# A change to a kernel

A Trainium2 kernel in raw Bass. Each change is traced through the code before it is run; then its result is given, and at the end why.

## The inputs

From the reference program:

~~~python
D_MODEL = 1024
BATCH = 1
SEQ = 256
DEPTH = 2
N_A = DEPTH // 2
N_B = DEPTH - N_A
GLA_HEADS = 4
GLA_DK = (D_MODEL // 2) // GLA_HEADS
GLA_DV = D_MODEL // GLA_HEADS
GLA_GATE_RANK = 16
GLA_TAU = 16.0
GLA_CHUNK = 64
GLA_COLS = (GLA_HEADS * GLA_DK, GLA_HEADS * GLA_DK, GLA_HEADS * GLA_DV, GLA_HEADS * GLA_DV, GLA_GATE_RANK)
GLA_SPLITS = list(np.cumsum(GLA_COLS)[:-1].tolist())
GLA_IN = int(sum(GLA_COLS))
DIFF_HEADS = 8
DIFF_DH = 64
DIFF_VD = 2 * DIFF_DH
Q_BLOCK = 128
MLP_HIDDEN = 4 * D_MODEL
NORM_EPS = 1e-6
DEPTH_2 = 1
MEM_LEN = 256
EPS = 1e-6
NEG_INF = -1e30
CONV_DIM = D_MODEL
CONV_KERNEL = 31
SSD_INNER = 2 * D_MODEL
SSD_HEAD_DIM = 64
SSD_HEADS = SSD_INNER // SSD_HEAD_DIM
SSD_GROUPS = 4
SSD_STATE = 128
SSD_CONV = 4
SSD_CHUNK = 128
SSD_XBC = SSD_INNER + 2 * SSD_GROUPS * SSD_STATE
ATTN_HEADS = 16
ATTN_KV_HEADS = 4
ATTN_HEAD_DIM = 64
ATTN_DIM = ATTN_HEADS * ATTN_HEAD_DIM
ATTN_KV_DIM = ATTN_KV_HEADS * ATTN_HEAD_DIM
ATTN_WINDOW = 128
def setup_inputs(seed=0):
    out = dict(first_inputs(seed))
    for name, value in second_inputs(seed + 1).items():
        if name != "x":
            out[name + "_2"] = value
    return out
def setup_inputs(seed=0):
    import zlib
    import numpy as np
    out = dict(_drawn_inputs(seed))
    spreads = {}
    factors = {'a_head_norm': 4.422,
     'kv_norm': 6.182,
     'k_norm': 8.0,
     'b_norm': 8.0,
     'b_q_norm': 8.0,
     'b_lambda': 8.0,
     'b_head_norm': 7.392,
     'rel_table_2': 8.0,
     'norm_mix_2': 8.0,
     'gate_bias_2': 8.0,
     'conv_dw_b_2': 8.0,
     'conv_ln_g_2': 8.0,
     'conv_ln_b_2': 25.029,
     'ssd_conv_b_2': 8.0,
     'ssd_D_2': 64.0,
     'ssd_norm_g_2': 8.0,
     'attn_q_norm_2': 8.0,
     'attn_k_norm_2': 8.0,
     'attn_sinks_2': 33.061,
     'norm_xattn_2': 8.0,
     'norm_mem_2': 8.0,
     'xattn_q_norm_2': 8.0,
     'xattn_k_norm_2': 8.0,
     'norm_mlp_2': 6.603}
    for name, (base, spread) in spreads.items():
        noise = np.random.default_rng([zlib.crc32(name.encode()), seed]).standard_normal(out[name].shape)
        drawn = base * np.exp(spread * noise) if base else spread * noise
        out[name] = __import__('jax').numpy.asarray(drawn.astype(out[name].dtype))
    for name, factor in factors.items():
        out[name] = (out[name] * factor).astype(out[name].dtype)
    return out
~~~

## The kernel

This version passes the check below. Parts that the changes do not touch are left out, as marked.

~~~python
from contextlib import ExitStack
import numpy as np
import concourse.bass as bass
from concourse import mybir
F32 = mybir.dt.float32
F32R = mybir.dt.float32r
BF16 = mybir.dt.bfloat16
ALU = mybir.AluOpType
ACT = mybir.ActivationFunctionType
AX = mybir.AxisListType
P = 128
D = 1024
T = 256
KC = D // P
NT = T // P
EPS = 1e-6
NEG = -1e30
GLA_HEADS, GLA_RANK, GLA_TAU = 4, 16, 16.0
DIFF_HEADS, DIFF_DH = 8, 64
LAMBDA_INIT = 0.8 - 0.6 * float(np.exp(-0.3))
TAPS, SSD_TAPS = 31, 4
SSD_HEADS, SSD_GROUPS = 32, 4
SWA_HEADS, SWA_KV, SWA_DH = 16, 4, 64
SWA_PAIRS = SWA_HEADS // 2
X_HEADS = 4
HID_GROUPS = 4
BAND = 3 * P
def region():
    def xbc(g):
        return [("xbc", 4 * g + k) for k in range(4)] + [("xbc", 16 + g), ("xbc", 20 + g)]
    def zs(g):
        return [("z", 4 * g + k) for k in range(4)]
    x, z = xbc(0), zs(0)
    out = x[0:2] + z[0:1] + x[2:4] + z[1:2] + x[4:6] + z[2:4]
    for g in range(3):
        x, gates = xbc(g + 1), [("gate", KC * g + n) for n in range(KC)]
        out += x + gates + zs(g + 1)
    return out + [("k", 0), ("k", 1), ("v", 0), ("v", 1)] + [("q", n) for n in range(8)]
REGION = region()
R_LEAD, R_GROUP, R_END = 10, 18, 76
# ... lines 41 to 46 stand in the diff
         xd=(2, 3), sc=(4, 5, 9, 10), combine=(9, 13), norm=8),
    dict(cb=0, quad=(1, 3, 8, 12), turn=(2, 3), y=(6, 7, 13, 14), sums=(11, 17), exp=(1, 3, 11, 12), eb=(7, 14), squares=(9, 16),
         xd=(2, 3), sc=(4, 5, 12, 13), combine=(8, 15), norm=5),
)
LN_MEAN, LN_VAR = 1, 5
NORM_SLOTS = list(range(10, 20))
def taps_of(chunks):
    pairs = [chunks[i:i + 2] for i in range(0, len(chunks), 2)]
    return [(i, k) for pair in pairs for k in range(TAPS) for i in pair]
DVE_TAPS, POOL_TAPS = taps_of([6, 7]), taps_of([0, 1, 2, 3, 4, 5])
PAIR_ADDS = TAPS - 1
DOWN = [[(k, n) for k in (j // 2 * 2, j // 2 * 2 + 1) for n in range(j % 2 * 4, j % 2 * 4 + 4)] for j in range(4)]
DOWN += [[(k, n) for n in (2 * p, 2 * p + 1) for k in range(4, 8)] for p in range(4)]
DIFF_OUT = [[(k, n) for k in (j // 2 * 2, j // 2 * 2 + 1) for n in range(j % 2 * 4, j % 2 * 4 + 4)] for j in range(6)]
DIFF_OUT += [[(k, n) for p in pairs for k in (6, 7) for n in (2 * p, 2 * p + 1)] for pairs in ((0, 1), (2, 3))]
HN_K, HN_Q = 2 * DIFF_HEADS, 2 * DIFF_HEADS + 2
PRODUCTS = 3
POOL_SQUARES = 2 * (KC - 2) - 1
C_QK, C_GG, C_GV, C_GO, C_M0 = 0, 8, 16, 24, 32
C_DK, C_DVQ, C_DO, C_M1 = 96, 104, 120, 128
C_CONV, C_R, C_CO, C_Y0, C_Y1 = 192, 208, 284, 292, 300
C_XK, C_XV, C_YC, C_MIX, C_XQ, C_XO, C_M2 = 308, 316, 324, 332, 340, 348, 356
CHUNKS = 420
SLABS = CHUNKS // 2
XA_GLA, XA_MLP0, XA_DIFF, XA_MLP1, XA_MIX, XA_CONV, XA_Y1, XA_SWA, XA_XQ, XA_MLP2 = range(10)
XB_GLA, XB_MLP0, XB_DQ, XB_DO, XB_MLP1, XB_NORM, XB_Y0, XB_MEM, XB_MIX, XB_XO, XB_MLP2 = 0, 1, 5, 6, 7, 11, 12, 13, 14, 15, 16
RING = 4
AHEAD = 3
HI_SLOTS = 4
BANKS = 4
DIFF_BANK = 4
DVQ_AHEAD = 6
DIFF_OPERAND_AT = {8: 0, 9: 1, 10: 2, 11: 3, 12: 4, 14: 5}
DIFF_FILL_AT = {10: 0, 11: 1, 12: 2, 14: 3}
Q_AT = [i for i in range(2 * DIFF_HEADS) if i % 4 < 2]
SWA_BANK = 4
S_Y0, S_Y1, S_XK, S_XV, S_END = 8, 16, 24, 32, 40
S_GROUP3 = R_END - R_LEAD - 3 * R_GROUP
NORMED = [s for s in range(R_END) if REGION[s][0] in ("k", "q")]
S_STATS = 21
S_DUP = (5, 6)
# ... lines 88 to 94 left out
PARAMS = [
    ("a_norm", 8), ("a_head_norm", 2), ("kv_norm", 8), ("b_norm", 8), ("mlp_norm0", 8), ("mlp_norm1", 8),
    ("k_norm", 1), ("b_q_norm", 1), ("b_head_norm", 1), ("norm_mix", 8), ("conv_b", 8), ("ln_g", 8), ("ln_b", 8),
    ("conv_w", KC * TAPS), ("ssd_conv_b", 24), ("ssd_conv_w", 24 * SSD_TAPS), ("ssd_D", 16), ("ssd_norm", 16),
# ... lines 99 to 115 left out
def program(nc, w_d, par_d, con_d, gm_d, x_d, mem_d, band_d, out_d):
    ctx = ExitStack()
    with ctx:
        def sb(name, shape, dt=F32):
            return ctx.enter_context(nc.sbuf_tensor(name, shape, dt))
        def sem(name):
            return ctx.enter_context(nc.semaphore(name))
        raw = sb("raw", [P, RING, 2, D])
        w_hi = sb("w_hi", [P, HI_SLOTS, KC, P], F32R)
        w_lo = sb("w_lo", [P, HI_SLOTS, KC, P], BF16)
# ... lines 126 to 147 left out
        class XSet:
            def __init__(self, name):
# ... lines 150 to 152 left out
                self.hi_done, self.lo_done, self.bf_done = sem(name + "_hi_done"), sem(name + "_lo_done"), sem(name + "_bf_done")
# ... lines 154 to 223 left out
        s_bc = cut(2, T)
        s_z_at = cut.at
        s_z = cut(4, T)
        PADW = TAPS - 1 + T
        c_in_at = cut.at
        c_in = cut(KC, PADW)
        c_out = cut(KC, T)
        s_tmp = cut(2, T)
        s_prod = cut(2, T)
        temps_at = cut.at
        s_xd2 = cut(512)
        s_xd = cut(NT, 512)
        s_e_at = cut.at
        s_e = cut(2, 4 * P)
        s_sc = cut(2, 4 * P)
        s_cb = cut(3, P)
        s_off = cut(2, P)
        s_sq = cut(2, T)
        s_eb = rstd_mem[:].rearrange("p (a b) -> p a b", a=2)
        s_rg = sumsq
        c_tmp = Cut(s_e_at)(2, T)
        c_prod = (hn_rb, hn_sqb, s_prod)
        c_sq = (hn_sqb[:, 0], hn_sqb[:, 1], hn_rb[:, 0], hn_rb[:, 1], s_prod[:, 0], s_prod[:, 1], sqtmp[:], lnt[:, 0])
        w_k2, w_v, w_q = s_tmp, Cut(s_bc_at)(NT, 256), Cut(c_in_at)(8, T)
        cut = Cut(temps_at)
        w_kd = cut(SWA_KV, T)
        w_bias = cut(2, 2, T)
        w_p = cut(2, 2, T + 1)
        w_pt = cut(2, 2, T)
        w_st = cut(2, 8)
        x_rk = cut(2, T)
        w_o = c_out
        x_sq = Cut(s_z_at)(2, 2, T)
        x_mem = x_k = Cut(s_x_at)(KC, T)
        x_v = Cut(s_x_at + KC * T)(NT, D)
        x_q = Cut(gate_b_at)(KC, T)
        cut = Cut(gate_c_at)
        x_p = cut(2, 2, T)
        x_pt = cut(2, 2, T)
        x_st = Cut(0)(2, 8)
# ... lines 264 to 269 stand in the diff
        split_hi, split_lo = sem("split_hi"), sem("split_lo")
        par_done, con_done, mask_done, mem_in = [sem(n) for n in ("par_done", "con_done", "mask_done", "mem_in")]
        norm_in, in_done = sem("norm_in"), [sem("in_done0"), sem("in_done1")]
        set_done, bf_set, pad_set = sem("set_done"), sem("bf_set"), sem("pad_set")
        sq_step = sem("sq_step")
        stat_mm, ln_done, rstd_done = sem("stat_mm"), sem("ln_done"), sem("rstd_done")
        sq_done = sem("sq_done")
        hn_sq, hn_mm, hn_ln, hn_r, hn_out = [sem("hn_" + n) for n in ("sq", "mm", "ln", "r", "out")]
        out_done = sem("out_done")
        band_set, band_mm, band_out, band_in = sem("band_set"), sem("band_mm"), sem("band_out"), [sem("band_in0"), sem("band_in1")]
        dve_step = sem("dve_step")
        act_step = sem("act_step")
        ga = {n: sem("g_" + n) for n in ("z", "zs", "logit", "abs", "sp", "la", "d", "e", "qk", "s", "m", "silu",
                                         "c", "x", "o", "sq", "og", "n", "r", "on")}
        da = {n: sem("d_" + n) for n in ("s", "max", "p", "a", "t", "at", "o", "sq", "n", "r", "on", "lam", "lame", "half")}
        ca = {n: sem("c_" + n) for n in ("sig", "in", "tap", "prod", "add", "mean", "xc", "sq", "var", "r", "norm", "silu")}
        sa = {n: sem("s_" + n) for n in ("tap", "silu", "z", "dtf", "dts", "dt", "dtx", "dta", "dte", "da", "cs", "bias", "x", "xd", "cb", "cbs", "c", "e",
                                         "sc", "y", "yd", "sq", "n", "r", "on", "eb", "nx", "gb")}
        merged_done = sem("merged_done")
        gate_done = sem("gate_done")
        wa = {n: sem("w_" + n) for n in ("dup", "kd", "s", "ss", "max", "m", "p", "r", "t", "pt", "o", "out")}
        xa = {n: sem("x_" + n) for n in ("sq", "mm", "r", "out", "s", "max", "p", "n", "t", "pt", "o")}
        block = ctx.enter_context(nc.Block())
        def stat_rstd(bank=6):
            return ps[:, bank, 0:T]
        def stat_tok(bank=6):
            return ps[:, bank, T:T + NT]
        def down_sums(n):
            return ps[:, 4 + n // 2, n % 2 * T:(n % 2 + 1) * T]
        def down_pair(p):
            return ps[:, 4 + p, :].rearrange("p (n t) -> p n t", n=2)
        def gate_sums(n):
            return ps[:, n // 2, n % 2 * T:(n % 2 + 1) * T]
        def gate_pair(p):
            return ps[:, p, :].rearrange("p (n t) -> p n t", n=2)
        def diff_sums(n):
            return gate_sums(n)
        def gla_out(h):
            return ps[:, (2, 2, 4, 6)[h], :]
        def gla_sums(h):
# ... lines 310 to 325 left out
        def _(sp):
# ... lines 327 to 329 left out
            for s in range(RING):
                sp.dma_start(raw[:, s].rearrange("p a b -> p (a b)"), w_d[s]).then_inc(slab_in[s], 16)
# ... lines 332 to 337 left out
            def slab(s, i):
                sp.wait_ge(hi_done, 2 * (s - RING) + 2)
                sp.wait_ge(lo_done, 2 * (s - RING) + 2)
                sp.dma_start(raw[:, i].rearrange("p a b -> p (a b)"),
                             w_d[bass.ds(s, 1)].rearrange("o p a -> p (o a)")).then_inc(slab_in[i], 16)
            with sp.Fori(1, SLABS // RING) as r:
                for i in range(RING):
                    slab(RING * r + i, i)
            for s in range(SLABS // RING * RING, SLABS):
                slab(s, s % RING)
        @block.tensor
        def _(pe):
# ... lines 350 to 353 left out
            def chunk_hi(c, j, X, build, banks=BANKS):
                s, bank = j % HI_SLOTS, j % banks
                pe.wait_ge(hi_done, c + 1)
                if not isinstance(c, int) or c >= banks:
                    pe.wait_ge(bank_free, c - banks + 1)
                for k in range(KC):
                    if build is not None:
                        pe.wait_ge(X.lo_done, KC * build + k + 1)
                    mm(ps[:, bank, 0:T], w_hi[:, s, k], X.hi[:, k], start=k == 0, stop=False)
                    mm(ps[:, bank, 0:T], w_hi[:, s, k], X.lo[:, k], start=False, stop=False)
            def chunk_rest(c, j, X, build, banks=BANKS):
                s, bank = j % HI_SLOTS, j % banks
                pe.wait_ge(lo_done, c + 1)
                for k in range(KC):
                    if build is not None:
                        pe.wait_ge(X.bf_done, KC * build + k + 1)
                    last = mm(ps[:, bank, 0:T], w_lo[:, s, k], X.bf[:, k], start=False, stop=k == KC - 1)
                last.then_inc(gemm_done, 1)
            def opening_chunk(c, j, X, build, evicted):
                s, bank, late = j % HI_SLOTS, j % BANKS, (6, 7)
                to = ps[:, bank, 0:T]
                def products(ks):
                    for k in ks:
                        pe.wait_ge(X.lo_done, KC * build + k + 1)
                        mm(to, w_hi[:, s, k], X.hi[:, k], start=k == 0, stop=False)
                        mm(to, w_hi[:, s, k], X.lo[:, k], start=False, stop=False)
                def rests(ks):
                    for k in ks:
                        pe.wait_ge(X.bf_done, KC * build + k + 1)
                        last = mm(to, w_lo[:, s, k], X.bf[:, k], start=False, stop=k == KC - 1)
                    return last
                pe.wait_ge(hi_done, c + 1)
                pe.wait_ge(bank_free, evicted)
                products(range(6))
                pe.wait_ge(lo_done, c + 1)
# ... lines 389 to 391 left out
            def token_half(c, X, build, banks=BANKS):
                t = c % 2
                first, bank = c - t, c % banks
                s = slice(first % HI_SLOTS, first % HI_SLOTS + 2)
                at = slice(t * P, (t + 1) * P)
                pe.wait_ge(hi_done, first + 2)
                pe.wait_ge(lo_done, first + 2)
                pe.wait_ge(bank_free, c - banks + 1)
                if build is not None:
                    pe.wait_ge(X.bf_done, KC * build + KC)
                    pe.wait_ge(X.lo_done, KC * build + KC)
                to = ps[:, bank, 0:T].rearrange("p (s n) -> p s n", s=2)
                for k in range(KC):
                    mm(to, X.hi[:, k, at], w_hi[:, s, k], start=k == 0, stop=False)
                    mm(to, X.lo[:, k, at], w_hi[:, s, k], start=False, stop=False)
                for k in range(KC):
                    last = mm(to, X.bf[:, k, at], w_lo[:, s, k], start=False, stop=k == KC - 1)
# ... lines 409 to 412 left out
            def square_chunk(c, slot, j, X, build, sums, first, last):
                s, ready = slot % HI_SLOTS, {0: (0, 1), 2: (2, 3), 4: (4, 5, 6, 7)}.get(j, ())
                pe.wait_ge(hi_done, c + 1)
                for i, (k, n) in enumerate(DOWN[j]):
                    if k in ready and n == DOWN[j][0][1]:
                        pe.wait_ge(X.lo_done, KC * build + k + 1)
                    opens = first and k == 0 and n % 2 == 0
                    mm(sums(n), w_hi[:, s, i], X.hi[:, k], start=opens, stop=False)
                    mm(sums(n), w_hi[:, s, i], X.lo[:, k], start=False, stop=False)
                pe.wait_ge(lo_done, c + 1)
                for i, (k, n) in enumerate(DOWN[j]):
                    if k in ready and n == DOWN[j][0][1]:
                        pe.wait_ge(X.bf_done, KC * build + k + 1)
                    done = mm(sums(n), w_lo[:, s, i], X.bf[:, k], start=False, stop=last and (k, n) == DOWN[j][-1] and j >= 4)
# ... lines 427 to 591 left out
            def v_or_q(i):
# ... lines 593 to 598 left out
                if i - 1 in Q_AT:
                    head_sums(DIFF_HEADS + Q_AT.index(i - 1))
# ... lines 601 to 616 left out
            def out_squares(j):
                c, order = C_DO + j, DIFF_OUT[j]
                s = c % HI_SLOTS
                parts = [order] if j < 6 else [order[0:4], order[4:8]]
                pe.wait_ge(hi_done, c + 1)
                for i, part in enumerate(parts):
                    for a, (k, n) in enumerate(part, len(part) * i):
                        pe.wait_ge(XB.lo_done, KC * XB_DO + k + 1)
                        mm(diff_sums(n), w_hi[:, s, a], XB.hi[:, k], start=k == 0 and n % 2 == 0, stop=False)
                        mm(diff_sums(n), w_hi[:, s, a], XB.lo[:, k], start=False, stop=False)
                    pe.wait_ge(lo_done, c + 1)
                    for a, (k, n) in enumerate(part, len(part) * i):
                        pe.wait_ge(XB.bf_done, KC * XB_DO + k + 1)
                        last = mm(diff_sums(n), w_lo[:, s, a], XB.bf[:, k], start=False, stop=k == KC - 1 and n % 2 == 1)
# ... lines 631 to 680 left out
            chunk(C_CONV + 2, C_CONV + 2, XA, None)
            pe.wait_ge(sa["dts"], 1)
            for t in range(NT):
                last = nc.tensor.transpose(ps[:, 5, t * SSD_HEADS:(t + 1) * SSD_HEADS], dt_rows[:, t * P:(t + 1) * P],
                                           ident[0:SSD_HEADS, 0:SSD_HEADS])
            last.then_inc(sa["dt"], 1)
            chunks(C_CONV + 3, 5, XA, None)
            for c0 in (C_CONV + 8,):
                with pe.Fori(0, 1) as r:
                    for j in range(8):
                        chunk(c0 + 8 * r + j, c0 + j, XA, None)
            def region_chunk(s):
                c, bank = C_R + s, R_BANKS[s % 3]
                kind, n = REGION[s]
                tokens = kind == "v"
                first = c - n if tokens else c
                pe.wait_ge(hi_done, first + 2 if tokens else c + 1)
                if tokens:
                    pe.wait_ge(lo_done, first + 2)
                if s < 3:
                    pe.wait_ge(bank_free, C_CONV + (14, 14, 16)[s])
                else:
                    pe.wait_ge(freed[R_BANKS.index(bank)], s // 3)
                if tokens:
                    pair = slice(first % HI_SLOTS, first % HI_SLOTS + 2)
                    at = slice(n * P, (n + 1) * P)
                    to = ps[:, bank, 0:T].rearrange("p (s n) -> p s n", s=2)
                    for k in range(KC):
                        mm(to, XB.hi[:, k, at], w_hi[:, pair, k], start=k == 0, stop=False)
                        mm(to, XB.lo[:, k, at], w_hi[:, pair, k], start=False, stop=False)
                    for k in range(KC):
                        last = mm(to, XB.bf[:, k, at], w_lo[:, pair, k], start=False, stop=k == KC - 1)
                    if n == 0:
                        last.then_inc(token_done, 1)
                    else:
                        last.then_inc(gemm_done, 2)
                    return
                if s == 0:
                    pe.wait_ge(XB.lo_done, KC * XB_NORM + KC)
                    pe.wait_ge(XB.bf_done, KC * XB_NORM + KC)
# ... lines 721 to 727 stand in the diff
            da_m = s_small[:, 6]
            def running_sums():
                pe.wait_ge(sa["da"], 1)
                for t in range(NT):
                    at = slice(t * SSD_HEADS, (t + 1) * SSD_HEADS)
                    mm(ps[:, 4, 128 + t * SSD_HEADS:128 + (t + 1) * SSD_HEADS], upto_m, da_m[:, at], start=True, stop=True)
                last = mm(ps[:, 4, 256:256 + SSD_HEADS], ones[:], da_m[:, 0:SSD_HEADS], start=True, stop=True)
                last.then_inc(sa["cs"], 1)
            def ssd_cb(g):
                pe.wait_ge(sa["silu"], 6 * g + 6)
                if g:
                    pe.wait_ge(sa["e"], 4 * g)
                for i, (s, l) in enumerate(((0, 0), (1, 1), (0, 1))):
                    last = mm(ps[:, 5, i * P:(i + 1) * P], s_bc[:, 0, s * P:(s + 1) * P], s_bc[:, 1, l * P:(l + 1) * P], start=True, stop=True)
                last.then_inc(sa["cb"], 1)
            def ssd_turn(g, t):
                if t:
                    pe.wait_ge(sa["xd"], 3 * g + 1)
                elif g:
                    pe.wait_ge(sa["r"], g)
                else:
                    pe.wait_ge(sa["bias"], 1)
                for k in range(4):
                    last = nc.tensor.transpose(ps[:, 4, k * P:(k + 1) * P], s_x[:, 4 * g + k, t * P:(t + 1) * P], ident)
                last.then_inc(sa["x"], 1)
            def ssd_quad(g, q, t):
                n = (2 * g + q) * NT + t
                if q or t:
                    pe.wait_ge(sa["e"], n)
                else:
                    pe.wait_ge(sa["cbs"], g + 1)
                for i in range(4):
                    h = t * SSD_HEADS + 8 * g + 4 * q + i
                    mm(ps[:, 5, i * P:(i + 1) * P], da_m[:, h:h + 1].to_broadcast([P, P]), upto_m, start=i == 0, stop=False)
                last = mm(ps[:, 5, :].rearrange("p (h l) -> p h l", h=4), later_b[:], ident_b[:].unsqueeze(1).to_broadcast([P, 4, P]),
                          start=False, stop=True)
                last.then_inc(sa["c"], 1)
            def ssd_y(g, q, t):
                n = (2 * g + q) * NT + t
# ... lines 767 to 807 left out
            def norm_sums(i):
                if i in NORM_SLOTS:
                    k = NORM_SLOTS.index(i)
# ... lines 811 to 815 left out
            for s in range(R_END):
                g, i = (s - R_LEAD) // R_GROUP, (s - R_LEAD) % R_GROUP
# ... lines 818 to 821 left out
                if (g, i) == (3, LN_MEAN):
                    pe.wait_ge(ca["tap"], len(DVE_TAPS))
                    pe.wait_ge(ca["add"], len(POOL_TAPS) // 2 // TAPS * PAIR_ADDS)
# ... lines 825 to 846 left out
            def duplicate(pair):
                if pair == 0:
# ... lines 849 to 852 left out
                for g in range(2):
                    for i in range(2):
                        last = mm(ps[64 * i:64 * i + 64, 6, g * T:(g + 1) * T], ident[:, 64 * g:64 * g + 64], w_k2[:, pair], start=True, stop=True)
                last.then_inc(wa["dup"], 1)
            def s_chunk(m):
                ssd_step(3, S_GROUP3 + m)
                if m in S_DUP:
                    duplicate(S_DUP.index(m))
# ... lines 861 to 939 left out
            def x_values(h):
                pe.wait_ge(xa["pt"], h + 1)
                if h >= 2:
                    pe.wait_ge(XB.lo_done, KC * XB_XO + 2 * h - 2)
# ... lines 944 to 979 left out
        def _(act):
# ... lines 981 to 988 left out
            def cut_hi(c, j):
                if isinstance(c, int) and c >= CHUNKS:
                    return
                if j % 2 == 0:
                    if isinstance(c, int):
                        act.wait_ge(slab_in[j // 2 % RING], 16 * (c // 2 // RING + 1))
                    else:
                        act.wait_ge(slab_in[j // 2 % RING], 2 * (c - j % 8) + 16)
                if not isinstance(c, int) or c >= HI_SLOTS:
                    act.wait_ge(gemm_done, c - HI_SLOTS + 1)
                nc.scalar.copy(w_hi[:, j % HI_SLOTS].rearrange("p k n -> p (k n)"),
                               raw[:, j // 2 % RING, j % 2]).then_inc(hi_done, 1)
            def operand(X, build, k, src, gain=None):
                if gain is None:
                    nc.scalar.copy(X.hi[:, k], src).then_inc(X.hi_done, 1)
                    nc.scalar.copy(X.bf[:, k], src).then_inc(X.bf_done, 1)
                else:
                    A(X.hi[:, k], src, ACT.Copy, scale=gain).then_inc(X.hi_done, 1)
# ... lines 1007 to 1027 left out
            def residual(c0, X, build, gain):
                cut_hi(c0 + AHEAD, c0 + AHEAD)
                for n in range(8):
                    if n < 7:
                        cut_hi(c0 + n + 1 + AHEAD, c0 + n + 1 + AHEAD)
                    act.wait_ge(bank_free, c0 + n + 1)
                    operand(X, build, n, H[:, n], pcol(gain, n))
            def pair_operands(pair, c0, X, build, gain):
                act.wait_ge(bank_free, c0 + 2 * pair + 2)
                for n in (2 * pair, 2 * pair + 1):
                    A(X.hi[:, n], H[:, n], ACT.Copy, scale=pcol(gain, n)).then_inc(X.hi_done, 1)
                for n in (2 * pair, 2 * pair + 1):
                    A(X.bf[:, n], H[:, n], ACT.Copy, scale=pcol(gain, n)).then_inc(X.bf_done, 1)
            def mlp(c0, m, nu, stats_at, X, build, gain):
# ... lines 1042 to 1045 left out
                def group(g, first, last):
                    c = c0 + 16 * g
                    for j in range(8):
                        cut_hi(c + j + AHEAD, o + j + AHEAD)
# ... lines 1050 to 1053 left out
                    for j in range(8):
                        cut_hi(c + 8 + j + AHEAD, o + j + AHEAD)
# ... lines 1056 to 1067 left out
            for k in range(KC):
                act.wait_ge(in_done[k // 4], 16)
                A(XA.hi[:, k], H[:, k], ACT.Copy, scale=pcol("a_norm", k)).then_inc(XA.hi_done, 1)
# ... lines 1071 to 1080 left out
            for n in range(8):
                cut_hi(n + AHEAD, n + AHEAD)
# ... lines 1083 to 1114 left out
            def out_operand(h):
                act.wait_ge(ga["on"], h + 1)
                for half in range(2):
                    A(XB.hi[:, 2 * h + half], g_og[:, h % 2, half], ACT.Copy, scale=pcol("a_head_norm", half)).then_inc(XB.hi_done, 1)
                for half in range(2):
                    A(XB.bf[:, 2 * h + half], g_og[:, h % 2, half], ACT.Copy, scale=pcol("a_head_norm", half)).then_inc(XB.bf_done, 1)
            for u in range(2 * GLA_HEADS):
                for c in (8 + 2 * u, 9 + 2 * u):
                    cut_hi(c + AHEAD, c + AHEAD)
# ... lines 1124 to 1159 left out
            cut_hi(C_DK + AHEAD, C_DK + AHEAD)
            for n in range(9):
                if n < 7:
                    cut_hi(C_DK + n + 1 + AHEAD, C_DK + n + 1 + AHEAD)
                if n == 0:
                    rms(2, rstd, rtok)
                if n < 8:
                    A(XB.hi[:, n], H[:, n], ACT.Copy, scale=pcol("b_norm", n)).then_inc(XB.hi_done, 1)
# ... lines 1168 to 1176 left out
            def q_norm(i):
                if i - 1 in Q_AT:
                    h = Q_AT.index(i - 1)
                    head_sq(DIFF_HEADS + h, C_DVQ + i - 1, d_q[:, h])
                if i - 2 in Q_AT:
                    head_rstd(DIFF_HEADS + Q_AT.index(i - 2))
            def v_or_q(i):
                c = C_DVQ + i + AHEAD
# ... lines 1185 to 1228 left out
            for u in range(2 * DIFF_HEADS):
# ... lines 1230 to 1245 left out
                if u in DIFF_FILL_AT:
                    j = DIFF_FILL_AT[u]
                    cut_hi(C_DO + j + AHEAD, C_DO + j + AHEAD)
# ... lines 1249 to 1266 left out
            for n in range(2):
                cut_hi(C_CONV + n + AHEAD, C_CONV + n + AHEAD)
            rms(4, rstd)
            cut_hi(C_CONV + 2 + AHEAD, C_CONV + 2 + AHEAD)
# ... lines 1271 to 1276 left out
            def conv_products(n):
                for _ in range(n):
# ... lines 1279 to 1281 left out
                    w = pcol("conv_w", i * TAPS + k)
# ... lines 1283 to 1293 left out
            for n in range(16):
                if n > 2:
                    cut_hi(C_CONV + n + AHEAD, C_CONV + n + AHEAD)
# ... lines 1297 to 1305 left out
            def xbc_silu(n):
                evicted(REGION.index(("xbc", n)))
                x = s_x[:, n] if n < 16 else s_bc[:, (n - 16) // 4]
                A(x, x, ACT.Silu, bias=pcol("ssd_conv_b", n)).then_inc(sa["silu"], 1)
            def z_silu(n):
                s = REGION.index(("z", n))
                act.wait_ge(gemm_done, C_R + s + 1)
# ... lines 1313 to 1315 left out
            def gate_tanh(branch, n):
                if branch == 0 and n == 0:
                    act.wait_ge(sa["gb"], 1)
                evicted(REGION.index(("gate", KC * branch + n)))
# ... lines 1320 to 1388 left out
            def conv_operand(ks):
                act.wait_ge(gemm_done, C_R)
# ... lines 1391 to 1393 left out
            def norm_step(i):
                if i - 1 in NORM_SLOTS:
                    head_rstd(HN_K + NORM_SLOTS.index(i - 1))
                if i in NORM_SLOTS:
                    k = NORM_SLOTS.index(i)
# ... lines 1399 to 1401 left out
                    else:
                        act.wait_ge(bank_free, C_R + s + 1)
# ... lines 1404 to 1406 left out
            for s in range(R_END):
                cut_hi(C_R + s + AHEAD, C_R + s + AHEAD)
                g, i = (s - R_LEAD) // R_GROUP, (s - R_LEAD) % R_GROUP
# ... lines 1410 to 1417 left out
                if g < 3:
                    silu_step(g, i)
                    conv_products(PRODUCTS_AT[i])
# ... lines 1421 to 1454 left out
            def s_cast(m):
                cut_hi(C_CO + m + AHEAD, C_CO + m + AHEAD)
            def s_rest(m):
# ... lines 1458 to 1463 left out
                if m in S_DUP:
                    pair = S_DUP.index(m)
                    act.wait_ge(wa["dup"], pair + 1)
                    nc.scalar.copy(w_kd[:, 2 * pair:2 * pair + 2].rearrange("p a b -> p (a b)"), ps[:, 6, :]).then_inc(wa["kd"], 1)
# ... lines 1468 to 1480 left out
                if m in S_MEM:
                    k = S_MEM.index(m)
# ... lines 1483 to 1530 left out
            cut_hi(C_YC + AHEAD, C_YC + AHEAD)
            for n in range(KC):
                if n < 7:
                    cut_hi(C_YC + n + 1 + AHEAD, C_YC + n + 1 + AHEAD)
# ... lines 1535 to 1556 left out
            def ahead(n):
                cut_hi(C_XQ + n + AHEAD, C_XQ + n + AHEAD)
            ahead(0)
            ahead(1)
            rms(6, rstd)
            ahead(2)
            q_sq(0)
            ahead(3)
            pair_rstd(4)
            ahead(4)
            q_sq(1)
            x_exp(0)
            ahead(5)
            pair_rstd(5)
            q_sq(2)
            ahead(6)
            x_turned(0)
            x_exp(1)
            ahead(7)
            pair_rstd(6)
            x_operand(0)
            q_sq(3)
            x_turned(1)
            pair_rstd(7)
            x_exp(2)
            x_operand(1)
            x_turned(2)
            x_exp(3)
            x_operand(2)
            x_turned(3)
            x_operand(3)
            residual(C_XO, XA, XA_MLP2, "norm_mlp2")
            mlp(C_M2, 2, 7, 0, None, None, None)
            for n in range(KC):
                act.wait_ge(bank_free, C_M2 + 56 + n // 2 * 2 + 2)
                act.dma_start(out_d[:, n], H[:, n]).then_inc(out_done, 16)
            act.wait_ge(out_done, 16 * KC)
        @block.vector
        def _(dve):
            V = nc.vector
            TT, TS, STT = V.tensor_tensor, V.tensor_scalar, V.scalar_tensor_tensor
            step = [0]
            def done(ins):
                ins.then_inc(dve_step, 1)
# ... lines 1601 to 1611 stand in the diff
            def operand_lo(X, n, k, src, gain=None):
                dve.wait_ge(X.hi_done, n)
                hi = X.hi[:, k].bitcast(F32)
                if gain is None:
                    TT(X.lo[:, k], src, hi, ALU.subtract).then_inc(X.lo_done, 1)
                else:
                    STT(X.lo[:, k], src, gain, hi, ALU.mult, ALU.subtract).then_inc(X.lo_done, 1)
            def scaled(c, j, to, banks=BANKS):
                TT(to, got(c, j, banks), rstd[:], ALU.mult).then_inc(bank_free, 1)
            pairs = [GLA_HEADS + DIFF_HEADS // 2]
            def tokens(c, to, r, banks=BANKS):
                t = c % 2
                if t == 0:
                    pairs[0] += 1
                    dve.wait_ge(token_done, pairs[0])
                else:
                    dve.wait_ge(gemm_done, c + 1)
                TS(to[:, t], ps[:, c % banks, 0:T], r[:, t:t + 1], None, ALU.mult).then_inc(bank_free, 1)
            def residual(c0, X, build, gain):
                for n in range(8):
                    c = c0 + n
                    cut_lo(c + AHEAD, c + AHEAD)
                    TT(H[:, n], got(c, c), H[:, n], ALU.add).then_inc(bank_free, 1)
                    if n:
                        operand_lo(X, KC * build + n, n - 1, H[:, n - 1], pcol(gain, n - 1))
                operand_lo(X, KC * build + 8, 7, H[:, 7], pcol(gain, 7))
            def head_out(k, x, gain):
                dve.wait_ge(hn_r, k + 1)
                STT(x, x, gain, hn_rb[:, k % 2], ALU.mult, ALU.mult).then_inc(hn_out, 1)
            def pair_sum(pair, c0, sums):
                dve.wait_ge(gemm_done, c0 + 4 + pair + 1)
                add_pair(pair, sums)
            def add_pair(pair, sums):
                h = H[:, 2 * pair:2 * pair + 2]
                TT(h, sums, h, ALU.add).then_inc(bank_free, 2)
            def pair_lo(pair, X, build, gain):
                for n in (2 * pair, 2 * pair + 1):
                    operand_lo(X, KC * build + n + 1, n, H[:, n], pcol(gain, n))
            def last_squares(nu):
                done(TT(hn_sqb[:], H[:, 6:8], H[:, 6:8], ALU.mult))
# ... lines 1652 to 1654 left out
            def mlp(c0, m, nu, xb_build0, X, build, gain):
                o = c0 % 8
                def group(g, first, last):
                    c = c0 + 16 * g
                    n0 = KC * (xb_build0 + g)
                    for j in range(8):
                        cut_lo(c + j + AHEAD, o + j + AHEAD)
                        i = 32 * m + 8 * g + j
                        if not isinstance(i, int) or i >= 2:
# ... lines 1664 to 1669 left out
                    for j in range(8):
                        if last and j >= 5:
                            pair_sum(j - 5, c0 + 56, down_pair(j - 5))
                        if not last or X is None or j <= 5:
                            cut_lo(c + 8 + j + AHEAD, o + j + AHEAD)
# ... lines 1675 to 1682 left out
                    if last and X is not None:
                        pair_lo(3, X, build, gain)
                        last_squares(nu + 1)
                        for j in (6, 7):
                            cut_lo(c + 8 + j + AHEAD, o + j + AHEAD)
# ... lines 1688 to 1693 left out
            for c in range(AHEAD):
                cut_lo(c, c)
            dve.wait_ge(split_hi, 1)
            TT(z_lo, pcol("w_z", 0, Z_COLS), z_hi.bitcast(F32), ALU.subtract).then_inc(split_lo, 1)
            for n in range(8):
                cut_lo(n + AHEAD, n + AHEAD)
# ... lines 1700 to 1709 left out
            for t in range(NT):
                dve.wait_ge(ga["sp"], t + 1)
                STT(g_la[:, t], ps[:, 4 + t, :], 0.0, g_lt[:, t], ALU.min, ALU.subtract).then_inc(ga["la"], 1)
# ... lines 1713 to 1735 left out
            def gated(h):
                dve.wait_ge(ga["sq"], h + 1)
                dve.wait_ge(ga["silu"], 1)
                if h >= 2:
                    dve.wait_ge(XB.bf_done, 2 * (h - 1))
                    dve.wait_ge(XB.lo_done, 2 * (h - 1))
# ... lines 1742 to 1745 left out
            for u in range(2 * GLA_HEADS + 2):
# ... lines 1747 to 1752 left out
                if u < 2 * GLA_HEADS:
                    for c in (8 + 2 * u, 9 + 2 * u):
                        cut_lo(c + AHEAD, c + AHEAD)
# ... lines 1756 to 1791 left out
            for n in range(10):
                if n < 8:
                    cut_lo(C_DK + n + AHEAD, C_DK + n + AHEAD)
# ... lines 1795 to 1800 left out
            def v_or_q(i):
                if i - 1 in Q_AT:
                    c = C_DVQ + i - 1
                    dve.wait_ge(bank_free, c)
                    scaled(c, c, d_q[:, Q_AT.index(i - 1)], banks=2)
                if 0 < i < 2 * DIFF_HEADS:
                    c = C_DVQ + i + AHEAD - 1
                    cut_lo(c, c)
            def q_out(i):
                if i - 3 in Q_AT:
                    h = Q_AT.index(i - 3)
# ... lines 1812 to 1816 left out
            done(TT(d_lam[:, 4:5], d_lam[:, 3:4], d_lam[:, 2:3], ALU.subtract))
# ... lines 1818 to 1839 left out
            for u in range(2 * DIFF_HEADS):
# ... lines 1841 to 1844 left out
                if u in DIFF_FILL_AT:
                    j = DIFF_FILL_AT[u]
                    cut_lo(C_DO + j + AHEAD - 1, C_DO + j + AHEAD - 1)
# ... lines 1848 to 1878 left out
            TT(dt_lo.rearrange("p k h -> p (k h)"), pcol("w_dt", 0, KC * SSD_HEADS),
               dt_hi.rearrange("p k h -> p (k h)").bitcast(F32), ALU.subtract).then_inc(split_lo, 1)
# ... lines 1881 to 1884 left out
            def conv_taps(count):
                for _ in range(count):
# ... lines 1887 to 1889 left out
                    x, w = c_in[:, i, k:k + T], pcol("conv_w", i * TAPS + k)
# ... lines 1891 to 1893 left out
                    else:
                        dve.wait_ge(ca["tap"], DVE_TAPS.index((i, k - 1)) + 1)
                        to = tap_sums(i) if k < TAPS - 1 else c_out[:, i]
                        STT(to, x, w, tap_sums(i), ALU.mult, ALU.add).then_inc(ca["tap"], 1)
            def conv_in(i):
                dve.wait_ge(ca["sig"], i + 1)
                TT(c_in[:, i, TAPS - 1:], c_in[:, i, TAPS - 1:], c_tmp[:, i % 2], ALU.mult).then_inc(ca["in"], 1)
            def norm_x(k):
                if k >= 2:
                    dve.wait_ge(XB.bf_done, KC * XB_NORM + k - 1)
                    dve.wait_ge(XB.lo_done, KC * XB_NORM + k - 1)
                STT(s_tmp[:, k % 2], H[:, k], pcol("norm_mix", k), rstd[:], ALU.mult, ALU.mult).then_inc(sa["nx"], 1)
            for n in range(16):
                c = C_CONV + n
                i = n // 2
                cut_lo(c + AHEAD, c + AHEAD)
# ... lines 1910 to 1913 left out
                scaled(c, c, c_in[:, i, TAPS - 1:] if n % 2 == 0 else c_tmp[:, i % 2])
# ... lines 1915 to 1938 left out
            def evict(s):
# ... lines 1940 to 1942 left out
                c, x = C_R + s, ps[:, R_BANKS[s % 3], 0:T]
# ... lines 1944 to 1996 left out
            def ssd_combine(g, q):
# ... lines 1998 to 2009 left out
                s = REGION.index(("z", 4 * g + 3))
# ... lines 2011 to 2032 left out
            def norm_out(i):
                if i - 2 in NORM_SLOTS:
                    k = NORM_SLOTS.index(i - 2)
# ... lines 2036 to 2040 left out
            for s in range(R_END):
                cut_lo(C_R + s + AHEAD, C_R + s + AHEAD)
                g, i = (s - R_LEAD) // R_GROUP, (s - R_LEAD) % R_GROUP
# ... lines 2044 to 2087 left out
            def s_lo(m):
                cut_lo(C_CO + m + AHEAD, C_CO + m + AHEAD)
# ... lines 2090 to 2105 left out
            def s_rest(m):
# ... lines 2107 to 2116 left out
                if m in S_MEM:
                    k = S_MEM.index(m)
# ... lines 2119 to 2163 left out
            for n in range(KC):
                cut_lo(C_YC + n + AHEAD, C_YC + n + AHEAD)
# ... lines 2166 to 2171 left out
            def xq_chunk(n):
                c = C_XQ + n
                cut_lo(c + AHEAD, c + AHEAD)
# ... lines 2175 to 2221 left out
        def _(pool):
            G = nc.gpsimd
            steps = [0]
            def sum_squares(nu, src, ready, base, n=KC):
                for k in range(n):
                    pool.wait_ge(ready, base(k))
                    if k == 0:
                        if nu:
                            pool.wait_ge(stat_mm, nu)
                        G.tensor_tensor(sumsq[:], src[:, k], src[:, k], ALU.mult).then_inc(sq_step, 1)
                        steps[0] += 1
                    else:
                        pool.wait_ge(sq_step, steps[0])
                        G.tensor_tensor(sqtmp[:], src[:, k], src[:, k], ALU.mult).then_inc(sq_step, 1)
                        steps[0] += 1
                        pool.wait_ge(sq_step, steps[0])
                        G.tensor_tensor(sumsq[:], sumsq[:], sqtmp[:], ALU.add).then_inc(sq_step, 1)
                        steps[0] += 1
            def first_squares():
                for i in range(4):
                    pool.wait_ge(in_done[i // 2], 16)
                    h = H[:, 2 * i:2 * i + 2]
                    G.tensor_tensor(x_squares[:, min(i, 1)], h, h, ALU.mult).then_inc(sq_step, 1)
                    steps[0] += 1
                    if i:
                        pool.wait_ge(sq_step, steps[0])
                        G.tensor_tensor(x_squares[:, 0], x_squares[:, 0], x_squares[:, 1], ALU.add).then_inc(sq_step, 1)
                        steps[0] += 1
                        pool.wait_ge(sq_step, steps[0])
                G.tensor_tensor(sumsq[:], x_squares[:, 0, 0:T], x_squares[:, 0, T:2 * T], ALU.add).then_inc(sq_step, 2 * KC - 1 - steps[0])
                steps[0] = 2 * KC - 1
            def residual_squares(nu, c0):
                sum_squares(nu, H, bank_free, lambda k: c0 + k + 1)
            def pair_squares(nu, c0):
                sum_squares(nu, H, bank_free, lambda k: c0 + k // 2 * 2 + 2, KC - 2)
                steps[0] += 2 * KC - 1 - POOL_SQUARES
            def mlp(c0, m, xb_build0):
                def group(g):
                    for j in range(8):
                        pool.wait_ge(bank_free, c0 + 16 * g + j + 1)
                        pool.wait_ge(XB.lo_done, KC * (xb_build0 + g) + j - 1)
                        pool.wait_ge(XB.bf_done, KC * (xb_build0 + g) + j - 1)
                        G.tensor_tensor(m_sq[:, j % 2], m_relu[:, j % 2], m_relu[:, j % 2], ALU.mult).then_inc(sq_done, 1)
                for g in range(HID_GROUPS):
                    group(g)
            G.memset(ones[:], 1.0)
            G.memset(eps[:], EPS)
            G.memset(one[:], 1.0).then_inc(set_done, 1)
            G.memset(g_z, 1.0).then_inc(ga["zs"], 1)
            first_squares()
            for h in range(GLA_HEADS - 1):
                pool.wait_ge(ga["og"], h + 1)
                pool.wait_ge(ga["r"], h + 1)
                G.tensor_tensor(g_og[:, h % 2], g_og[:, h % 2], g_ro[:, h % 2].unsqueeze(1).to_broadcast([P, 2, T]),
                                ALU.mult).then_inc(ga["on"], 1)
            pair_squares(1, C_GO)
            mlp(C_M0, 0, XB_MLP0)
            pair_squares(2, C_M0 + 56)
            pool.wait_ge(gemm_done, C_DK)
            pool.wait_ge(bank_free, C_DK)
            for k in range(KC):
                G.tensor_scalar(XB.bf[:, k], H[:, k], pcol("b_norm", k), None, ALU.mult).then_inc(XB.bf_done, 1)
            pair_squares(3, C_DO)
            mlp(C_M1, 1, XB_MLP1)
# ... lines 2286 to 2296 stand in the diff
            pool.wait_ge(sa["on"], 4 * SSD_GROUPS)
            def bias(u):
                p, t = u // 2, u % 2
                nk = (t + 1) * P
                if u >= 2:
                    pool.wait_ge(wa["ss"], u - 1)
                skew = bass.AP(band_d.tensor, 2 * p * BAND + P - 1 + (1 - t) * P, [[SWA_HEADS * BAND - 1, P], [BAND, 2], [1, nk]])
                pool.dma_start(w_bias[:, u % 2, :, 0:nk], skew).then_inc(band_in[u % 2], 16)
            def mem_square(k):
                pool.wait_ge(mem_in, 16)
                if k == 0:
                    pool.wait_ge(stat_mm, 5)
                    G.tensor_tensor(sumsq[:], x_mem[:, k], x_mem[:, k], ALU.mult).then_inc(sq_step, 1)
                    steps[0] += 1
                    return
                pool.wait_ge(sq_step, steps[0])
                G.tensor_tensor(sqtmp[:], x_mem[:, k], x_mem[:, k], ALU.mult).then_inc(sq_step, 1)
                steps[0] += 1
                pool.wait_ge(sq_step, steps[0])
                G.tensor_tensor(sumsq[:], sumsq[:], sqtmp[:], ALU.add).then_inc(sq_step, 1)
                steps[0] += 1
            bias(0)
            bias(1)
            pool.wait_ge(XB.bf_done, KC * (XB_Y0 + 1))
            pool.wait_ge(XB.lo_done, KC * (XB_Y0 + 1))
            pool.dma_start(x_mem, mem_d).then_inc(mem_in, 16)
            for u in range(2, 2 * SWA_PAIRS):
                bias(u)
                if 2 <= u < 6:
                    mem_square(2 * (u - 2))
                    mem_square(2 * (u - 2) + 1)
            residual_squares(6, C_MIX)
            residual_squares(7, C_XO)
            mlp(C_M2, 2, XB_MLP2)
def constants():
    i = np.arange(P)
    con = np.zeros((P, NCON), np.float32)
    def put(name, a):
        con[0:a.shape[0], CCOL[name]:CCOL[name] + a.shape[1]] = a
# ... lines 2336 to 2361 left out
def stream(x):
# ... lines 2363 to 2373 left out
    def turns(a, b):
        return [c for pair in zip(a, b) for c in pair]
# ... lines 2376 to 2389 left out
    assert len(out) == CHUNKS
# ... lines 2391 to 2394 left out
def parameters(x):
# ... lines 2396 to 2419 left out
    put("conv_w", x["conv_dw_w_2"][0].reshape(TAPS, KC, P).transpose(2, 1, 0).reshape(P, -1))
# ... lines 2421 to 2446 left out
~~~

## The check

Each version is built for the chip and then run in the instruction-level simulator with its race detector on. The run must end, and the outputs must be finite and agree with the reference within bounds. A version can fail by a data race, a semaphore race, a deadlock, NaN or inf, wrong values, a read of memory that it has not written, or a refusal by the build. The simulator fills memory that was never written with NaN and refuses most reads of bytes that still belong to an earlier tile.

## Change 1, to the kernel above

~~~diff
--- before.py
+++ after.py
@@ -41,6 +41,9 @@
 R_BANKS = (1, 0, 3)
 PRODUCTS_AT = (0, 2, 4, 2, 4, 2, 4, 2, 3, 4, 3, 4, 0, 1, 1, 1, 1, 3)
 TAPS_AT = (2, 0, 0, 0, 0, 0, 0, 2, 1, 0, 1, 3, 3, 0, 3, 3, 3, 3)
+POOL_LO_AT = (1, 4, 7)
+CONV_PRODUCTS = 38
+POOL_LO = [R_LEAD + R_GROUP * g + i + 3 for g in range(3) for i in POOL_LO_AT]
 TANH_AT = {14: (0, 1), 15: (2, 3, 4), 16: (5, 6, 7)}
 SLOTS = (
     dict(cb=0, quad=(1, 3, 5, 7), turn=(2, 3), y=(6, 8, 11, 12), sums=(12, 16), exp=(1, 3, 5, 7), eb=(8, 12), squares=(10, 14),
@@ -264,6 +267,7 @@
         slab_in = [sem(f"slab_in{i}") for i in range(RING)]
         hi_done = sem("hi_done")
         lo_done = sem("lo_done")
+        pool_lo = sem("pool_lo")
         gemm_done, token_done = sem("gemm_done"), sem("token_done")
         bank_free = sem("bank_free")
         freed = [sem(f"freed{i}") for i in range(len(R_BANKS))]
@@ -721,7 +725,10 @@
                 for k in range(KC):
                     mm(ps[:, bank, 0:T], w_hi[:, c % HI_SLOTS, k], XB.hi[:, k], start=k == 0, stop=False)
                     mm(ps[:, bank, 0:T], w_hi[:, c % HI_SLOTS, k], XB.lo[:, k], start=False, stop=False)
-                pe.wait_ge(lo_done, c + 1)
+                if s in POOL_LO:
+                    pe.wait_ge(pool_lo, POOL_LO.index(s) + 1)
+                else:
+                    pe.wait_ge(lo_done, c if s - 1 in POOL_LO else c + 1)
                 for k in range(KC):
                     last = mm(ps[:, bank, 0:T], w_lo[:, c % HI_SLOTS, k], XB.bf[:, k], start=False, stop=k == KC - 1)
                 last.then_inc(gemm_done, 1)
@@ -1601,11 +1608,15 @@
                 step[0] += 1
                 dve.wait_ge(dve_step, step[0])
             def cut_lo(c, j):
-                if isinstance(c, int) and c >= CHUNKS:
+                if isinstance(c, int) and (c >= CHUNKS or c - C_R in POOL_LO):
                     return
                 dve.wait_ge(hi_done, c + 1)
+                after_pool = isinstance(c, int) and c - 2 - C_R in POOL_LO
+                if after_pool:
+                    dve.wait_ge(pool_lo, POOL_LO.index(c - 2 - C_R) + 1)
                 TT(w_lo[:, j % HI_SLOTS].rearrange("p k n -> p (k n)"), raw[:, j // 2 % RING, j % 2],
-                   w_hi[:, j % HI_SLOTS].rearrange("p k n -> p (k n)").bitcast(F32), ALU.subtract).then_inc(lo_done, 1)
+                   w_hi[:, j % HI_SLOTS].rearrange("p k n -> p (k n)").bitcast(F32),
+                   ALU.subtract).then_inc(lo_done, 2 if after_pool else 1)
             def got(c, j, banks=BANKS):
                 dve.wait_ge(gemm_done, c + 1)
                 return ps[:, j % banks, 0:T]
@@ -2286,11 +2297,25 @@
             pair_squares(4, C_M1 + 56)
             pool.wait_ge(band_out, 16)
             G.memset(c_in[:, :, 0:TAPS - 1], 0.0).then_inc(pad_set, 1)
+            lo_at = [0]
+            def products_by(s):
+                n = CONV_PRODUCTS + 5 * (R_LEAD // 2)
+                for i in range(R_LEAD, s):
+                    n += PRODUCTS_AT[(i - R_LEAD) % R_GROUP]
+                return n
+            def low_part(s):
+                c = C_R + s
+                pool.wait_ge(hi_done, c + 1)
+                G.tensor_tensor(w_lo[:, c % HI_SLOTS].rearrange("p k n -> p (k n)"), raw[:, c // 2 % RING, c % 2],
+                                w_hi[:, c % HI_SLOTS].rearrange("p k n -> p (k n)").bitcast(F32), ALU.subtract).then_inc(pool_lo, 1)
             for pair in range(len(POOL_TAPS) // 2 // TAPS):
                 both = c_out[:, 2 * pair:2 * pair + 2]
                 for k in range(1, TAPS):
                     a = PAIR_ADDS * pair + k - 1
                     pool.wait_ge(ca["prod"], 2 * (TAPS * pair + k + 1))
+                    while lo_at[0] < len(POOL_LO) and products_by(POOL_LO[lo_at[0]] - AHEAD) < 2 * (TAPS * pair + k + 1):
+                        low_part(POOL_LO[lo_at[0]])
+                        lo_at[0] += 1
                     if k > 1:
                         pool.wait_ge(ca["add"], a)
                     G.tensor_tensor(both, both, c_prod[a % PRODUCTS][:], ALU.add).then_inc(ca["add"], 1)
~~~

### Trace

1. The diff, hunk by hunk.
 - Constants: `POOL_LO_AT = (1, 4, 7)`, `CONV_PRODUCTS = 38`, and `POOL_LO`. With R_LEAD 10 and R_GROUP 18, `POOL_LO` is 14, 17, 20, 32, 35, 38, 50, 53, 56. With C_R 208 these are chunks 222, 225, 228, 240, 243, 246, 258, 261, 264.
 - A new semaphore `pool_lo`.
 - `region_chunk` on PE: chunks in the list wait on `pool_lo`, the next one waits for `lo_done` at c, others at c + 1.
 - `cut_lo` on DVE: listed chunks are skipped. The chunk two later waits on `pool_lo` and increments `lo_done` by 2.
 - Pool: `low_part` reads `raw` and `w_hi`, writes `w_lo`, and increments `pool_lo`. It is placed among the pair adds by `products_by`.
 - The SP queue, which refills `raw` by `slab`, is not altered.

2. The count of `lo_done` on the first triple. After chunk 221 the value is 222. Chunk 222 is skipped. Chunk 223 gives 223. Chunk 224 waits for `pool_lo` 1 and gives 225. Chunk 225 is skipped. Chunk 226: 226 - 2 - 208 = 16 is not in the list, so it adds 1, giving 226, with no Pool wait. Chunk 227: 17 is in the list, so it waits for `pool_lo` 2 and gives 228. Chunk 228 is skipped, 229 gives 229, and 230 waits for `pool_lo` 3 and gives 231. The total is restored after each triple, and the last (264) is restored at 266.

3. Does PE read `w_lo` too early? Chunk 225 (s = 17) waits for `pool_lo` 2, its own part. Chunk 226 (s - 1 = 17) waits for `lo_done` at 226, reached by its own cut. Chunk 227 waits for 228, reached by its own cut. A middle trip, s = 35, is c = 243: PE waits for `pool_lo` index 4 + 1 = 5, and 244 waits for `lo_done` 244. No listed slot is of kind `v`, since those lie after the third group. Every PE read is covered.

4. Are the `w_lo` and `w_hi` slots safe? `low_part(17)` waits for `hi_done` 226. ACT's `cut_hi` of 225 waited for `gemm_done` at 225 - 4 + 1 = 222, so chunk 221, the earlier user of slot 1, is finished. ACT's next overwrite of `w_hi` slot 1, for chunk 229, waits for `gemm_done` 226. That needs PE's chunk 225, which follows `pool_lo` 2. Closed for both.

5. Is the Pool instruction legal? All three operands are in SBUF, with the inputs float32 and float32r bitcast to F32, and the output bf16. The Trainium skill's GPSIMD page denies that engine PSUM. The operands match what DVE used. Each starts at partition 0, so every core works on its own 16 partitions.

6. Can the placement deadlock? `products_by(s)` starts at 38 + 25 = 63.
 - s = 14: `products_by(11)` = 63. The first loop threshold above it is at pair 1, k = 1, 2 * 33 = 66. Products 66 to 69 come in slot 12, so ACT issues the needed one after `cut_hi` of 222 in slot 11. DVE blocks on `pool_lo` only at slot 13, for chunk 224.
 - s = 17: `products_by(14)` = 71, threshold 72, in slot 14, where chunk 225 was cut at the start. DVE blocks at slot 16.
 - s = 20: `products_by(17)` = 81, threshold 82, in slot 17.
 - s = 35: `products_by(32)` = 112, threshold 114, in slot 32. A group adds 41, so the last, s = 56, gives 163 and threshold 164, in slot 53.
 The last group ends at 186 = 6 * 31, so the constant agrees with the number of Pool taps. On the printed lines Pool waits for products that ACT issues before DVE's block. The bodies of `conv_products` and `silu_step` are left out in part, so this closes only as far as printed. No cycle shows.

7. Who overwrites `raw`, and what does that wait for? `slab(s, i)` has `sp.wait_ge(hi_done, 2 * (s - RING) + 2)` and `sp.wait_ge(lo_done, 2 * (s - RING) + 2)`, then a DMA into `raw[:, i]`. For Pool chunk 222, slab 111 holds 222 and 223, and its refill waits for `lo_done` 224. The value goes from 223 to 225 only at chunk 224's cut, which waited for `pool_lo` 1. That even case closes. Chunks 228, 240, 246, 258 and 264 are even as well.

8. The odd case: chunk 225. Pool reads `raw[:, 225 // 2 % 4, 1]`, which is `raw[:, 0, 1]`. Slab 112 holds 224 and 225. Slab 116 refills slot 0 and waits for `hi_done` 226 and `lo_done` 226. By step 2, `lo_done` reaches 226 at the cut of chunk 226, and that cut does not wait on `pool_lo`. So the refill may be issued while Pool has not yet read the odd half. The count of 226 comes from chunks 0 to 224 without 222 missing, plus 226. Chunk 225 is not in it.

9. Does another path put `low_part(17)` ahead of chunk 226's cut? That cut waits for `hi_done` 227. ACT's `cut_hi` of 226 is at the start of slot 15 and waits for `gemm_done` 223, chunk 222, which proves only `pool_lo` 1. DVE's earlier slots need evictions of chunks up to 221, no more. Neither needs PE's chunk 225.

10. Could ACT's product ring give the order? By slot 15 ACT has issued 71 + 4 = 75 products. Product 75 belongs to tap pair 38, pair 1 with k = 6, so a = 30 + 5 = 35. It writes `c_prod[35 % 3]`, and reuse of that buffer needs add 32. `low_part(17)` stands before the add at threshold 72, k = 4, a = 33. Add 32 precedes `low_part` in Pool's stream, so its completion says nothing about that read. The exact wait in `conv_products` is left out, but three buffers require only add 32. The order would need add 33.

11. Is the read perhaps early enough in time? It waits for product 72 in ACT's slot 14, and takes a two-input Pool pass over 1024 elements. The GPSIMD page puts such work at about half VectorE's rate, so it may well be running when DVE cuts 226 in slot 15. Time is not an order in any case. The SP queue has no wait on `pool_lo`. The same gap returns at 243 (slab 121, refill waits for 244, reached by 244's own cut) and at 261 (slab 130, refill waits for 262).

12. Weighing. Waits on `lo_done` still meet increments from DVE alone, and `pool_lo` comes from Pool alone, so no ambiguous semaphore is seen. No space growth matters. The unordered pair is the SP refill of `raw[:, 0]` with slab 116 against Pool's subtraction for chunk 225, and it stands whatever the timing. The forecast is a data race on `raw`, met first in the first region group.

Verdict before the run: it fails with a data race (chance of passing: 6 in 100).

### Result

The version failed with a data race.

~~~text
RaceCondition: Single-core race (core 0)
WRITE(raw) without proper synchronization with prior op READ(raw) which is Pool instruction #172, but this WRITE is only synchronized with Pool instructions through #171. The current op is SDMA packets on HWDGE queue of SP (qSPDynamicHW) engines 0,1,2,3,4,5,6,7,8,9,10,11,12,13,14,15 (#122 on engine 0).
Prior Instruction I-19456 :  PL TensorTensor wait:S[hi_done]>=226 out=[dt.bfloat16@w_lo_set+1024:[[4096, 128], [1, 1024]]] in=[dt.float32@raw_set+1024:[[8192, 128], [1, 1024]], dt.float32@w_hi_set+1024:[[4096, 128], [1, 1024]]] op=AluOpType.subtract  update:S[pool_lo]++1
Current Instruction I-81 :  SP DMACopy out=[dt.float32@raw_set:[[8192, 128], [1, 2048]], R64[SP_bcreg0_lo:SP_bcreg0_hi]] in=[dt.float32@weights_set:R[SP_tmp_79][[2048, 128], [1, 2048]], R64[SP_bcreg0_lo:SP_bcreg0_hi]] queue=qSPDynamicHW mode=Copy oob_is_err=True cce_op=AluOpType.bypass single_packet=False ant_dge_precooked=True  update:S[slab_in0]+=16
~~~

## Trying a fix

Step 8 found it: Pool instruction #172, waiting for `hi_done` 226, is `low_part(17)` for chunk 225; SP's write to `raw` slot 0 is the refill, freed by chunk 226's unguarded cut. Chunks 243 and 261 repeat it. That cut must wait on `pool_lo`.

~~~diff
--- before.py
+++ after.py
@@ -1612,7 +1612,7 @@
                     return
                 dve.wait_ge(hi_done, c + 1)
-                after_pool = isinstance(c, int) and c - 2 - C_R in POOL_LO
+                after_pool = [k + 1 for k, s in enumerate(POOL_LO) if isinstance(c, int) and C_R + s + 2 - s % 2 == c]
                 if after_pool:
-                    dve.wait_ge(pool_lo, POOL_LO.index(c - 2 - C_R) + 1)
+                    dve.wait_ge(pool_lo, after_pool[0])
                 TT(w_lo[:, j % HI_SLOTS].rearrange("p k n -> p (k n)"), raw[:, j // 2 % RING, j % 2],
                    w_hi[:, j % HI_SLOTS].rearrange("p k n -> p (k n)").bitcast(F32),
~~~

Cuts 226, 244 and 262 now wait for Pool and raise `lo_done` by 2, so each refill follows Pool's read; even cases stay. Counts run 225, 227, 228, meeting PE's waits. The new risk is DVE blocking a slot earlier. Product 72 belongs to ACT's slot 14, before `cut_hi` of 226, which DVE awaits anyway; 114 and 154 fall likewise. Left-out bodies leave slight doubt, as may a hidden second fault. Chance of passing: 88 in 100.

The patched version passed the check.

The run confirms that the order closes the race and that blocking DVE one chunk earlier in three places does not deadlock. It was not run on a chip. The patch cures the fault. All nine chunks stay on Pool, and it gives up the overlap of Pool's odd low parts with the very next DVE cut. "That cut must wait on `pool_lo`" is too strong: a matching wait before SP's refill would also order it.

## Why change 1 failed

A refill is safe only if every read of the old data is ordered before it; where it waits on counts alone, each read must come before the increments that reach at least one of those counts. `slab` asks for `hi_done` and `lo_done` at `2 * (s - RING) + 2`. Before change 1, DVE cut every chunk in order, so that one count covered both halves of a slab.

A chip would be exposed too: by the overview page of the Trainium skill, engines synchronize only through semaphores, so Pool could subtract from refilled weights. Actual damage there is not run.

The trace in hindsight. Step 8 decided it, and steps 9 and 10 rightly looked for another ordering path and found none. The message confirms the slot, the half and the missing order, and so settles that the product ring does not order the read before the refill. Step 10 rested in part on the left-out body of `conv_products`, as did step 6 on that and `silu_step`. The pass of the patched version shows no hang with Pool's parts where change 1 placed them, even with the earlier waits. The later pairs named in step 11, chunks 243 and 261, follow by the same arithmetic. The failing run stopped before them, and the patched run passed with both guarded.

To carry over. When part of a counted chain of work moves to another engine with its own semaphore, recompute what each remaining wait on the old count proves, especially the DMA refill of the shared source buffer, for both halves of a two-chunk slab.
